# A change to a kernel

A Trainium2 kernel in raw Bass. Each change is traced through the code before it is run; then its result is given, and at the end why.

## The inputs

From the reference program:

~~~python
D_MODEL = 1024
BATCH = 1
SEQ = 256
DEPTH = 2
GRID_W = 64
CTX_LEN = 256
N_MIXERS = 2
N_ATTN_LAYERS = (DEPTH + N_MIXERS - 1) // N_MIXERS
N_LRU_LAYERS = DEPTH // N_MIXERS
HEAD_DIM = 64
N_HEADS = D_MODEL // HEAD_DIM
N_KV_HEADS = 4
GQA_GROUP = N_HEADS // N_KV_HEADS
WINDOW = 128
BLOCK = 128
ROPE_BASE = 10000.0
D_RNN = 1280
LRU_BLOCK_W = 256
N_LRU_BLOCKS = D_RNN // LRU_BLOCK_W
CONV_W = 4
CONV_LEFT = 2
LRU_C = 8.0
D_FF = 4 * D_MODEL
N_MOD = 6
EPS = 1e-6
NEG_INF = -1e30
DEPTH_2 = 1
N_Q_HEADS = 8
N_KV_HEADS_2 = 2
GQA_GROUP_2 = N_Q_HEADS // N_KV_HEADS_2
ATTN_W = N_Q_HEADS * HEAD_DIM
KV_W = N_KV_HEADS_2 * HEAD_DIM
Q_BLOCK = 128
ROPE_THETA = 10000.0
SSD_HEAD_DIM = 64
SSD_HEADS = 8
SSD_W = SSD_HEADS * SSD_HEAD_DIM
SSD_GROUPS = 2
HEADS_PER_GROUP = SSD_HEADS // SSD_GROUPS
D_STATE = 64
D_CONV = 7
CONV_CH = SSD_W + 2 * SSD_GROUPS * D_STATE
CHUNK = 128
SPLIT_SIZES = (ATTN_W, KV_W, KV_W, SSD_W, CONV_CH, 2 * SSD_HEADS, 2 * D_MODEL)
N_EXPERT_GROUPS = 4
def setup_inputs(seed=0):
    out = dict(first_inputs(seed))
    for name, value in second_inputs(seed + 1).items():
        if name != "x":
            out[name + "_2"] = value
    return out
def setup_inputs(seed=0):
    import zlib
    import numpy as np
    out = dict(_drawn_inputs(seed))
    spreads = {}
    factors = {'attn_sink': 8.0,
     'lru_conv_b': 2.769,
     'lru_b_a': 47.172,
     'lru_b_i': 23.423,
     'b_gate_2': 2.882,
     'q_norm_w_2': 8.0,
     'k_norm_w_2': 7.913,
     'conv_b_2': 3.245,
     'ssd_norm_w_2': 3.311,
     'b_router_group_2': 8.0,
     'b_router_expert_2': 20.876,
     'norm_ffn_w_2': 3.922}
    for name, (base, spread) in spreads.items():
        noise = np.random.default_rng([zlib.crc32(name.encode()), seed]).standard_normal(out[name].shape)
        drawn = base * np.exp(spread * noise) if base else spread * noise
        out[name] = __import__('jax').numpy.asarray(drawn.astype(out[name].dtype))
    for name, factor in factors.items():
        out[name] = (out[name] * factor).astype(out[name].dtype)
    return out
~~~

## The kernel

This version passes the check below. Parts that the changes do not touch are left out, as marked.

~~~python
import math
from contextlib import ExitStack
import numpy as np
import concourse.bass as bass
from concourse import mybir
from concourse.alu_op_type import AluOpType as ALU
ACT = mybir.ActivationFunctionType
F32 = mybir.dt.float32
F32R = mybir.dt.float32r
BF16 = mybir.dt.bfloat16
I32 = mybir.dt.int32
AX = mybir.AxisListType
ds = bass.ds
P = 128
D = 1024
KT = D // P
TX = 256
FF = 4096
HD = 64
# ... lines 20 to 22 left out
NSTAGE = 4
# ... lines 24 to 41 left out
        self.sem, self.psum = sem, psum
        self.uses = [0] * 8
        self.full = [0] * 8
        self.entry = {}
    def bank(self, key):
        return self.psum[self.entry[key]["b"]]
    def freed(self, key):
        e = self.entry[key]
        return f"bank{e['b']}_free", e["k"]
class Lane:
    def __init__(self, eng, name, plan):
        self.eng, self.name, self.plan, self.sem = eng, name, plan, plan.sem
# ... lines 54 to 63 left out
    def mark(self, name=None):
        name = name or self.name + "_step"
        c = self.count[name] = self.count.get(name, 0) + 1
        self.last = (name, Affine(c, self.per.get(name, 0), self.trips))
        return self.sem(name), 1
    def own(self):
        return self.at(*self.last)
    def bank_free(self, b):
        return self.at(f"bank{b}_free", Affine(self.plan.uses[b], self.uper.get(b, 0) if self.i is not None else 0))
    def take(self, key, b):
        k, per = self.plan.uses[b], self.uper.get(b, 0) if self.i is not None else 0
        self.plan.uses[b] += 1
        self.plan.entry[key] = {"b": b, "k": Affine(k + 1, per, self.trips)}
        return self.plan.psum[b]
    def fill(self, key):
        pair = self.mark(f"bank{self.plan.entry[key]['b']}_full")
        self.plan.entry[key]["full"] = self.last
        return pair
    def filled(self, key):
        return self.at(*self.plan.entry[key]["full"])
    def free(self, key):
        self.last = self.plan.freed(key)
        return self.sem(self.last[0]), 1
    def freed(self, key):
        return self.at(*self.plan.freed(key))
# ... lines 89 to 126 left out
def build(nc, x, c, ctx_in, c_ctx, ada_w, ada_b, norm_g, mlp_w1, mlp_w2, attn_w_qkv, attn_w_o, attn_sink,
          lru_w_in, lru_conv_w, lru_conv_b, lru_w_a, lru_b_a, lru_w_i, lru_b_i, lru_lam, lru_w_out,
          norm_mix_w_2, w_in_2, b_gate_2, q_norm_w_2, k_norm_w_2, w_attn_o_2, conv_w_2, conv_b_2,
# ... lines 130 to 132 left out
    with ExitStack() as stack:
        slab = {}
        def sb(name, shape, dt=F32):
            slab[name] = -(-nc.sbuf_base // 32) * 32
            return stack.enter_context(nc.sbuf_tensor(name, shape, dt))
        sems = {}
        def sem(name):
            if name not in sems:
                sems[name] = stack.enter_context(nc.semaphore(name))
            return sems[name]
        psum = [stack.enter_context(nc.psum_tensor(f"bank{b}", [P, 512], F32)) for b in range(8)]
        plan = Plan(sem, psum)
# ... lines 145 to 148 left out
        hhi = sb("act_hi", [P, KT, 512], F32R)
        hlo = sb("act_lo", [P, KT, 512], F32R)
        fhi = sb("ff_hi", [P, 4, 512], F32R)
        flo = sb("ff_lo", [P, 4, 512], F32R)
        RING_PAIRS = [(t, q) for q in (2, 3, 0, 1) for t in ("weights_hi", "weights_lo")]
        ada_in = [nc.alloc_sbuf_tensor_at(f"ada_rows_in{j}", [P, 2048], F32, offset=at)
                  for j, at in enumerate([slab["ff_hi"], slab["ff_lo"], slab["act_hi"], slab["act_hi"] + 8192,
# ... lines 156 to 162 stand in the diff
        ada_m = sb("ada_sums", [P, 512])
        params = sb("params", [P, 4, P])
        MC = sb("mod_cols", [P, 2, 6, KT, 2])
        ident = sb("ident", [P, P])
# ... lines 167 to 169 left out
        pick = sb("pick", [P, 8])
        colA = sb("col_scale", [P, KT, 2])
        colB = sb("col_shift", [P, KT, 2])
# ... lines 173 to 198 left out
        def alias(name, off, *shape):
            return nc.alloc_sbuf_tensor_at(name, [P, *shape], F32R, offset=slab["work"] + 4 * off)
# ... lines 201 to 205 left out
        def work(off, *shape):
            n = int(np.prod(shape))
            v = WORK[:, off:off + n]
            if len(shape) == 2:
                return v.rearrange("p (a b) -> p a b", a=shape[0])
            if len(shape) == 3:
                return v.rearrange("p (a b c) -> p a b c", a=shape[0], b=shape[1])
            return v
        ROWS = [
# ... lines 215 to 219 left out
            (1, 100, conv_b_2.rearrange("l (a b) -> (l a) b", b=P)),
            (2, 0, lru_conv_w.rearrange("l r (a b) -> (l r a) b", b=P)),
            (2, 40, lru_conv_b.rearrange("l (a b) -> (l a) b", b=P)),
# ... lines 223 to 231 stand in the diff
        def gain(layer, r):
            return GM[:, layer * 32 + r * 8:layer * 32 + r * 8 + 8]
        def unit_of(kind, *args):
            if kind == "kn":
                w, k, n = args
# ... lines 237 to 253 left out
        def late(ln, u):
            return ln.i is None and TOTAL[0] and u >= first_expert_unit()
# ... lines 256 to 263 left out
        def load_unit(sp, unit):
# ... lines 265 to 267 left out
            if late(sp, u):
                before = u - len(expert_stage)
                if before < first_expert_unit():
                    before = u - NSTAGE if slot < NSTAGE else -1
                if before >= 0:
                    sp.eng.wait_ge(sem("lo_ready"), before + 1)
            elif u >= NSTAGE:
                sp.eng.wait_ge(*sp.at("lo_ready", Affine(u - NSTAGE + 1, per)))
            dims, src = unit
            dst = landing(sp, u)[:]
            if len(dims) == 2:
                dst = dst.rearrange("p (a b) -> p a b", a=dims[0])
                sp.eng.dma_start(dst, src).then_inc(sem(f"stage{slot}_full"), 16)
            else:
                assert u in GATE_UNITS
                dst = dst.rearrange("p (a b c) -> p a b c", a=dims[0], b=dims[1])
                for a in range(2):
                    sp.eng.dma_start(dst[:, a], src[:, a]).then_inc(sem(f"stage{slot}_full"), 16)
# ... lines 286 to 296 left out
        def split_hi(act, n=1):
            for _ in range(n):
                u, per = act.unit, unit_step(act)
                if act.i is None and u >= CAP.get("act", TOTAL[0] - 12 * NEXP):
                    return
                if u >= NRING:
                    act.eng.wait_ge(*act.at(USED, Affine(u - NRING + 1, per)))
                act.eng.wait_ge(*act.at(*landed(act, u)))
                act.eng.activation(whi[u % NRING][:], landing(act, u)[:], ACT.Copy).then_inc(sem("hi_ready"), 1)
                act.unit += 1
        def split_lo(dve, n=1):
            for _ in range(n):
                u, per = dve.unit, unit_step(dve)
                if dve.i is None and u >= CAP.get("dve", TOTAL[0] - 12 * NEXP):
                    return
                if u >= NRING:
                    dve.eng.wait_ge(*dve.at(USED, Affine(u - NRING + 1, per)))
                dve.eng.wait_ge(*dve.at("hi_ready", Affine(u + 1, per)))
                dve.eng.tensor_tensor(wlo[u % NRING][:], landing(dve, u)[:],
                                      whi[u % NRING][:].bitcast(F32), ALU.subtract).then_inc(sem("lo_ready"), 1)
                dve.unit += 1
# ... lines 318 to 339 left out
        def norm_at(tag, what, n):
            return sem(f"norm_{what}"), n + (NORMS.index(tag) if what == "col" else 0)
        PAIRS, SINGLES = [(0, 1), (2, 3)], [(0,), (1,)]
        PARTS = {"n0b": PAIRS, "n1": PAIRS, "n1b": SINGLES, "n2": SINGLES, "n3": SINGLES}
# ... lines 344 to 352 left out
        def part_cols(tag, part):
            tiles = PARTS[tag][part]
# ... lines 355 to 361 left out
        def turn_pe(pe, tag, part, xn_of):
            tiles = PARTS[tag][part]
            per = KT // len(TURN_BANKS[tag][part])
            for d in range(KT):
# ... lines 366 to 369 left out
                for j, tt in enumerate(tiles):
                    if d == 0:
                        pe.eng.wait_ge(*tile_at(tag, "xn", tt))
                    m = pe.eng.transpose(ps[:, j * P:(j + 1) * P], xn_of(tt)[:, d * P:(d + 1) * P], ident[:])
                m.then_inc(*pe.mark("turned_pe"))
        def turn_act(act, tag, part, shift):
            cols, who = part_cols(tag, part), part if len(PARTS[tag][part]) == 2 else 0
            per = KT // len(TURN_BANKS[tag][part])
            for d in range(KT):
# ... lines 379 to 381 left out
                if not shift:
                    act.eng.activation(hhi[:, d, cols], ps, ACT.Copy,
                                       scale=colA[:, d, 0:1]).then_inc(*act.mark("turned_hi"))
                    continue
                act.eng.activation(hhi[:, d, cols], ps, ACT.Identity, scale=colA[:, d, who:who + 1],
                                   bias=colB[:, d, who:who + 1]).then_inc(*act.mark())
                if d >= 2:
                    act.eng.wait_ge(*turned_at(tag, "lo", part, d - 2))
                act.eng.activation(tbuf[:, d % 2, cols], ps, ACT.Identity, scale=colA[:, d, who:who + 1],
                                   bias=colB[:, d, who:who + 1]).then_inc(*act.mark("turned_hi"))
        def turn_dve(dve, tag, part, shift):
            cols = part_cols(tag, part)
            per = KT // len(TURN_BANKS[tag][part])
            for d in range(KT):
                dve.eng.wait_ge(*turned_at(tag, "hi", part, d if shift else d - d % per + per - 1))
# ... lines 397 to 404 left out
        def y_stats_act(act, tt, halves, name):
            for n, (ready, src, junk) in enumerate(halves):
                act.eng.wait_ge(*ready)
                act.eng.activation(junk, src, ACT.Square, accum_out=cc[:, 2 * tt + n:2 * tt + n + 1]).then_inc(
                    *act.mark("tile_y_square" if len(halves) == 2 else None))
            act.eng.wait_ge(*act.own())
            bias = cc[:, 28:29]
            if len(halves) == 2:
                bias = cc[:, 29:30]
                act.eng.activation(bias, cc[:, 2 * tt:2 * tt + 1], ACT.Identity, scale=1.0 / D,
                                   bias=cc[:, 28:29]).then_inc(*act.mark())
                act.eng.wait_ge(*act.own())
            last = 2 * tt + len(halves) - 1
            act.eng.activation(cc[:, 8 + tt:9 + tt], cc[:, last:last + 1], ACT.Sqrt, scale=1.0 / D,
                               bias=bias).then_inc(*act.mark("tile_" + name))
        def x_stats_act(act, tt, ready, junk):
# ... lines 421 to 423 left out
            act.eng.activation(cc[:, 20 + tt:21 + tt], cc[:, 16 + tt:17 + tt], ACT.Sqrt, scale=1.0 / D,
                               bias=cc[:, 28:29]).then_inc(*act.mark("tile_x_root"))
# ... lines 426 to 432 left out
        def xn_dve(dve, tag, tt, xn):
# ... lines 434 to 436 left out
            dve.eng.tensor_scalar(xn, XC[:, tt, :], cc[:, 24 + tt:25 + tt], None, ALU.mult).then_inc(*dve.mark("tile_xn"))
        def norm_act(act, tag, tiles, xn, shift, src_ready=None):
            for n, tt in enumerate(tiles):
                if src_ready:
                    act.eng.wait_ge(*src_ready(n))
                act.eng.activation(xn[:, n, :], XC[:, tt, :], ACT.Square,
# ... lines 443 to 467 stand in the diff
            dve.eng.tensor_scalar(ss[:, 0:n], ss[:, 0:n], 1.0 / D, EPS, ALU.mult, ALU.add).then_inc(*dve.mark("norm_ms"))
            dve.eng.wait_ge(*dve.own())
            dve.eng.wait_ge(*norm_at(tag, "sd", 1))
            dve.eng.reciprocal(ss[:, 4:4 + n], rstd[:, 0:n]).then_inc(*dve.mark())
# ... lines 472 to 495 stand in the diff
            return sum(ada_buf(j) == ada_buf(p) for j in range(p + 1) if (j < 8) == (p < 8))
        def ada_full(p):
            return f"ada_in{ada_buf(p)}_full" if p < 8 else f"ada_in{ada_buf(p)}_sp_full"
        def ada_before(p):
            return max([j for j in range(p) if ada_buf(j) == ada_buf(p)], default=None)
        def ring_before(p):
            pair = RING_PAIRS[ada_buf(p) - 6][1]
            return max(u for u in range(12) if u % NRING // 2 == pair) + 1
# ... lines 504 to 513 stand in the diff
        def ada_pe(pe, bank, n=1):
            for _ in range(n):
                p = pe.ada
                if p >= 48:
                    return
                pair, k = p // 8, p % 8
                if k == 0:
                    if plan.uses[bank]:
                        pe.eng.wait_ge(*pe.bank_free(bank))
                    pe.take(("ada", pair), bank)
                pe.eng.wait_ge(sem(ada_full(p)), 16 * ada_fills(p))
                for q in range(4):
                    m = pe.eng.matmul(psum[bank][32 * q:32 * q + 32, :], adastat[:, k, :],
                                      ada_in[ada_buf(p)][:, q * 512:q * 512 + 512], start=k == 0, stop=k == 7,
                                      skip_group_check=True)
                m.then_inc(sem("ada_used"), 1)
                if k == 7:
                    plan.entry[("ada", pair)]["full"] = ("ada_used", p + 1)
                pe.ada += 1
        def ada_cols_pe(pe, pair, bank):
            pe.eng.wait_ge(*pe.bank_free(bank))
            ps = pe.take(("ada", pair, "cols"), bank)
            for j in range(4):
                m = pe.eng.matmul(ps[:, 8 * j:8 * j + 8], ada_m[:, j * P:(j + 1) * P], pick[:, :],
                                  start=True, stop=True)
            m.then_inc(*pe.fill(("ada", pair, "cols")))
        def ada_act(act, pair):
# ... lines 541 to 543 left out
            act.eng.activation(ada_m[:], plan.bank(("ada", pair))[:], ACT.Copy).then_inc(*act.free(("ada", pair)))
        def ada_dve(dve, pair):
# ... lines 546 to 549 left out
            bias = params[:, 0, layer * 48 + m0 * 8:layer * 48 + m0 * 8 + 16].rearrange("p (q j) -> p q j", q=4)
# ... lines 551 to 608 left out
        def mlp_act(act, tag, ntt, nsplit):
            T = ntt * P
            for m in range(4):
# ... lines 612 to 615 left out
                act.eng.activation(tbuf[:, m % 2, 0:T], ps[:, 0:T], ACT.Relu).then_inc(*act.free((tag, "h", m)))
                act.eng.wait_ge(*act.own())
                act.eng.activation(fhi[:, m, 0:T], tbuf[:, m % 2, 0:T], ACT.Square).then_inc(*act.mark(tag + "_m"))
                split_hi(act, nsplit)
            split_hi(act, 4)
        def mlp_dve(dve, tag, ntt, Y, nsplit):
            T = ntt * P
            for m in range(4):
# ... lines 624 to 627 left out
                dve.eng.tensor_tensor(flo[:, m, 0:T], tbuf[:, m % 2, 0:T],
                                      fhi[:, m, 0:T].bitcast(F32), ALU.subtract).then_inc(*dve.mark(tag + "_f"))
# ... lines 630 to 669 left out
        def hidden_dve(dve, group, idx, m, cols):
# ... lines 671 to 674 left out
            dve.eng.tensor_tensor(flo[:, m, cols], tbuf[:, m % 2, cols], fhi[:, m, cols].bitcast(F32),
                                  ALU.subtract).then_inc(*dve.mark("ff_lo"))
# ... lines 677 to 745 left out
        FOUR, TWO = [0, 1, 2, 3], [0, 1]
# ... lines 747 to 751 left out
        xn0 = work(0, 4, D)
        xn = work(6144, 4, D)
# ... lines 754 to 770 left out
        R, I, SUM, GT = work(0, 4, 512), work(2048, 4, 512), work(5120, 10, TX), work(7680, 10, TX)
# ... lines 772 to 791 left out
        def rt(n, *shape):
            v = WORK[:, 7680 + 32 * n:7680 + 32 * n + int(np.prod(shape))]
            if len(shape) == 2:
                return v.rearrange("p (a b) -> p a b", a=shape[0])
            if len(shape) == 3:
                return v.rearrange("p (a b c) -> p a b c", a=shape[0], b=shape[1])
# ... lines 798 to 811 left out
        def slots(b):
            return (hhi, hlo, slice(TX + P * b, TX + P * b + P)) if b < 2 else (G3H, G3L, slice(0, P))
# ... lines 814 to 818 left out
        def small_loads(e):
            for a, n, src in ((0, 64, q_norm_w_2[0:1, :]), (64, 64, k_norm_w_2[0:1, :]),
# ... lines 821 to 823 left out
                e.dma_start(small[:, a:a + n], src.to_broadcast([P, n])).then_inc(sem("smalls"), 16)
            e.dma_start(wdt[:], w_in_2[0].rearrange("(k p) n -> p k n", p=P)[:, :, 2048:2064]).then_inc(
                sem("w_small"), 16)
            e.dma_start(wrt[:, :, 0:4], w_router_group_2[0].rearrange("(k p) n -> p k n", p=P)).then_inc(
                sem("w_small"), 16)
# ... lines 829 to 834 stand in the diff
                    if n == 0 and kq == 3:
                        sp.eng.dma_start(rope[:].rearrange("p a b c -> p (a b c)"), rope_tables).then_inc(sem("tables"), 16)
                        sp.eng.dma_start(sink[:], attn_sink[0:1, :].to_broadcast([P, 16])).then_inc(sem("sinks"), 16)
            small_loads(sp.eng)
            for n in range(2):
                for kq in range(4):
                    if n == 1 and kq == 0:
                        ada_load(sp.eng, 8, 48)
                    load_unit(sp, unit_of("kn", attn_w_o[0], 2 * kq, slice(n * 512, n * 512 + 512)))
            def mlp_units(layer, group):
                for what in MLP_ORDER:
                    if what[0] == "h":
                        load_unit(sp, unit_of("m", mlp_w1[layer], ds(group * 512 + int(what[1]) * P, P)))
                    elif what[0] == "y":
# ... lines 849 to 914 left out
            12 * NEXP,
        ))
# ... lines 917 to 935 stand in the diff
                    for tt in range(4):
                        b = (n % 2) * 4 + tt
# ... lines 938 to 943 left out
                        for kk in range(2):
                            k = 2 * kq + kk
                            if n == 0 and tt == 0:
                                t.wait_ge(*norm_at("n0", "h", k + 1))
                            m = three(pe, psum[b][:], wh[:, kk, :], wl[:, kk, :], hhi[:, k, tok], hlo[:, k, tok],
                                      k == 0, k == KT - 1, False)
# ... lines 950 to 955 stand in the diff
                        t.wait_ge(*pe.bank_free((n % 2) * 4 + tt))
                    ps = pe.take(("turn", n, tt), (n % 2) * 4 + tt)
                    t.wait_ge(*pe.freed(("qkv", n, tt)))
                    for j in range(4 if n < 2 else 2):
                        m = t.transpose(ps[:, j * P:(j + 1) * P], tm[:, tt, j * P:(j + 1) * P], ident[:])
                    m.then_inc(*pe.fill(("turn", n, tt)))
# ... lines 962 to 967 left out
            def scores(h):
                j, c, a, qt = HALVES[h]
                if h == 0:
                    t.wait_ge(sem("const"), 3)
                    for n in range(3):
                        for tt in range(4):
                            t.wait_ge(*pe.freed(("turn", n, tt)))
# ... lines 975 to 1590 left out
                scatter(2, 0)
                scatter(2, 1)
        @block.scalar
# ... lines 1594 to 1612 stand in the diff
                    ps = plan.bank(("qkv", n, tt))
                    if n:
                        s.wait_ge(*act.filled(("turn", n - 1, tt)))
                    if n < 2:
                        o = tm[:, tt, :].rearrange("p (j h e) -> p h j e", j=4, h=2)
                        i = s.activation(o, ps[:].rearrange("p (h j e) -> p h j e", h=2, j=4), ACT.Copy)
                    else:
                        s.activation(tm[:, tt, 0:256], ps[:, 0:256], ACT.Copy).then_inc(*act.mark())
                        i = s.activation(V[:, tt, :, :], ps[:, 256:512].rearrange("p (g e) -> p g e", g=4), ACT.Copy)
                    i.then_inc(*act.free(("qkv", n, tt)))
                    split_hi(act, 2)
            def turned_x(n):
                for tt in (0, 1):
                    s.wait_ge(*act.filled(("turn", n, tt)))
                    ps = plan.bank(("turn", n, tt))
                    dst = qT[:, 4 * n:4 * n + 4, tt * P:(tt + 1) * P] if n < 2 else kT[:, :, tt * P:(tt + 1) * P]
                    w = 4 if n < 2 else 2
                    s.activation(dst, ps[:, 0:w * P].rearrange("p (a b) -> p a b", a=w), ACT.Copy).then_inc(*act.free(("turn", n, tt)))
# ... lines 1631 to 1635 left out
            for h in range(33):
                if h < 32:
# ... lines 1638 to 1642 left out
                    for i in range(2):
                        s.wait_ge(*act.filled(("S", h, i)))
                        ps = plan.bank(("S", h, i))
                        s.activation(prob[h % 3][:, i, 0:nk], ps[:, 0:nk], ACT.Exp, bias=sm[:, 0, at + i:at + i + 1],
                                     scale=HD ** -0.5,
# ... lines 1648 to 1650 left out
                if h:
                    a = HALVES[h - 1][2]
                    for n in range(len(key_tiles(HALVES[h - 1][3])) // 2):
# ... lines 1654 to 1657 left out
                        s.activation(pT[:, 2 * n:2 * n + 2, a, :], ps[:].rearrange("p (k t) -> p k t", k=2),
                                     ACT.Copy).then_inc(*act.free(("PT", h - 1, n)))
                if h in ADA_TURN:
                    ada_act(act, ADA_TURN[h])
                if h == 28:
                    s.wait_ge(sem("ada_used"), 32)
                    CAP["act"] = 14
                    split_hi(act, 2)
                if h == 31:
                    s.wait_ge(sem("lam_abs"), 1)
                    s.activation(scr[:, 1, 0:20], scr[:, 0, 0:20], ACT.Exp, scale=-1.0).then_inc(*act.mark("lam_exp"))
            spread_act(act, "g0a", rows_a, 2)
            s.wait_ge(sem("ada_used"), 48)
# ... lines 1671 to 1686 left out
            s.wait_ge(*norm_at("n0b", "col", 1))
# ... lines 1688 to 1720 left out
            s.wait_ge(*norm_at("n1", "col", 1))
# ... lines 1722 to 1734 left out
            def lru_a(n):
                for m in (0, 1):
# ... lines 1737 to 1741 left out
                    s.activation(U[n % 2][:, m, :], ps[:], ACT.Identity, scale=params[:, 2, 20 + c:21 + c],
                                 bias=params[:, 2, 40 + c:41 + c]).then_inc(*act.mark("tap0"))
# ... lines 1744 to 1746 left out
            def lru_b(n):
                if n:
                    s.wait_ge(sem("lru_sum"), 2 * n)
                for kind, dst, col in (("a", R, 50), ("i", I, 70)):
                    for md in range(4):
# ... lines 1752 to 1754 left out
                        s.activation(dst[:, md, :], ps[:], ACT.Sigmoid,
                                     bias=params[:, 2, col + c:col + c + 1]).then_inc(*act.free((kind, n, md)))
                s.wait_ge(*act.own())
                s.wait_ge(sem("coef"), 1)
                for md in range(4):
                    c = (md % 2) * 10 + 2 * n + md // 2
                    s.activation(A[:, md, :], R[:, md, :], ACT.Exp, scale=coef[:, c:c + 1]).then_inc(*act.mark())
# ... lines 1762 to 1839 left out
            def xbc_tap(m):
                s.wait_ge(*act.filled(("xbc", m)))
                ps = plan.bank(("xbc", m))
                s.activation(xbt(m), ps[:, 0:TX], ACT.Identity, scale=params[:, 3, 18 + m:19 + m],
                             bias=params[:, 1, 100 + m:101 + m]).then_inc(*act.mark("tap0_2"))
# ... lines 1845 to 1860 left out
            for b in range(5):
# ... lines 1862 to 1869 left out
                for hh in range(4):
                    s.wait_ge(*act.filled(("S2", b, hh // 2)))
                    ps = plan.bank(("S2", b, hh // 2))
                    i = s.activation(prob2[:, hh, :], ps[:, (hh % 2) * 256:(hh % 2) * 256 + 256], ACT.Exp,
                                     bias=sm[:, 0, hh:hh + 1], scale=HD ** -0.5, accum_out=sm[:, 1, hh:hh + 1])
# ... lines 1875 to 1879 left out
                if b == 0:
                    s.wait_ge(sem("dt_abs"), 1)
                    s.activation(scr[:, 1, 0:32], scr[:, 0, 0:32], ACT.Exp, scale=-1.0).then_inc(*act.mark())
# ... lines 1883 to 1893 left out
            for tt in TWO:
                s.wait_ge(*act.filled(("xs", tt)))
                ps = plan.bank(("xs", tt))
                s.activation(xs[:, tt, :], ps[:], ACT.Copy).then_inc(*act.free(("xs", tt)))
# ... lines 1898 to 1912 left out
            for d in range(4):
# ... lines 1914 to 1917 left out
                s.activation(tbuf[:, d % 2, 0:TX], ps[:, 0:TX], ACT.Copy,
                             scale=params[:, 1, 96 + d:97 + d]).then_inc(*act.free(("turns", d)))
            split_hi(act, 4)
            for d in range(KT):
# ... lines 1922 to 1926 left out
                s.activation(tbuf[:, d % 2, 0:TX], ps[:, 0:TX], ACT.Copy).then_inc(*act.free(("turnm", d)))
# ... lines 1928 to 1930 left out
            s.wait_ge(*norm_at("n3", "col", 1))
            for part in range(2):
                turn_act(act, "n3", part, False)
            for tt in TWO:
                s.activation(XNH[:, tt, :], xn0[:, tt, :], ACT.Copy).then_inc(*act.mark("xn_hi"))
# ... lines 1936 to 1938 left out
            for d in range(KT):
                s.wait_ge(*act.filled(("gather", d)))
                ps = plan.bank(("gather", d))
                s.activation(hhi[:, d, TX:512], ps[:, 0:TX], ACT.Copy, scale=colA[:, d, 0:1]).then_inc(*act.mark())
                s.activation(G3H[:, d, :], ps[:, TX:384], ACT.Copy, scale=colA[:, d, 0:1]).then_inc(*act.mark("g_hi"))
                if d % 2:
                    split_hi(act, 1)
            for tt in TWO:
                s.wait_ge(*act.filled(("select", tt)))
                ps = plan.bank(("select", tt))
                s.activation(SELT[:, :, tt * P:tt * P + P], ps[:, 0:384].rearrange("p (b t) -> p b t", b=3),
                             ACT.Copy).then_inc(*act.free(("select", tt)))
            split_hi(act, 4)
            def expert_silu(p):
# ... lines 1953 to 1964 left out
                s.activation(tbuf[:, p % 2, :], ps[:], ACT.Silu).then_inc(*act.free(("h", p, 0)))
            def expert_hidden_hi(p):
                c0 = TX * (p % 2)
                if dense(p):
                    for half in range(2):
                        s.wait_ge(*act.freed(("h", p, 1, half)))
                        s.activation(fhi[:, 2 * half:2 * half + 2, c0:c0 + TX],
                                     silu_buf[:, half, :].rearrange("p (m t) -> p m t", m=2),
                                     ACT.Copy).then_inc(*act.mark("e_hi"))
# ... lines 1974 to 1976 left out
                s.activation(fhi[:, :, c0:c0 + P], ps[:].rearrange("p (f t) -> p f t", f=4),
                             ACT.Copy).then_inc(*act.mark("e_hi"))
            def block_hi(b):
                for n in range(2):
# ... lines 1981 to 1984 left out
                    s.activation(Yhl[:, 2 * (b % 2), n * 512:n * 512 + 512], ps[:], ACT.Copy).then_inc(*act.mark("y_hi"))
# ... lines 1986 to 1996 left out
        def _(v):
            dve = Lane(v, "dve", plan)
            def cols(layer, first, gain_row, name):
                for w in range(2):
                    v.scalar_tensor_tensor(out=colA[:, :, w], in0=MC[:, layer, first + 1, :, w], scalar=1.0,
                                           in1=gain(layer, gain_row), op0=ALU.add, op1=ALU.mult).then_inc(*dve.mark())
                v.tensor_copy(colB[:], MC[:, layer, first, :, :]).then_inc(*dve.mark(name))
# ... lines 2004 to 2026 left out
            v.memset(adastat[:], 0.0).then_inc(*dve.mark())
            v.wait_ge(*dve.own())
# ... lines 2029 to 2040 stand in the diff
                h4 = heads // 2 if heads == 8 else heads
                if heads == 8:
                    o = dst.rearrange("p (j h e) -> p h j e", j=4, h=2)
                    i0 = src.rearrange("p (h j e) -> p h j e", h=2, j=4)
                    cb = cosb.unsqueeze(1).unsqueeze(1).to_broadcast([P, 2, 4, HD])
                    t2 = tmp.rearrange("p (h j e) -> p h j e", h=2, j=4)
                else:
                    o = dst.rearrange("p (j e) -> p j e", j=heads)
                    i0 = src.rearrange("p (j e) -> p j e", j=heads)
# ... lines 2050 to 2052 left out
                sw = src.rearrange("p (h s a e) -> p h s a e", h=heads, s=2, a=2)
# ... lines 2054 to 2060 left out
            def keep_x(n):
                for tt in (0, 1):
                    v.wait_ge(*dve.filled(("qkv", n, tt)))
                    ps = plan.bank(("qkv", n, tt))
                    if n:
                        v.wait_ge(*dve.filled(("turn", n - 1, tt)))
                    heads = 8 if n < 2 else 4
                    i = swap_rope(ps, tt, n, heads, tm[:, tt, 0:heads * 64], tbuf[:, tt, 0:heads * 64])
# ... lines 2069 to 2073 left out
            def turned_ctx(n):
                for tt in (2, 3):
                    v.wait_ge(*dve.filled(("turn", n, tt)))
# ... lines 2077 to 2079 left out
                    v.tensor_copy(dst, ps[:, 0:w * P].rearrange("p (a b) -> p a b", a=w)).then_inc(*dve.free(("turn", n, tt)))
# ... lines 2081 to 2094 left out
            for h in range(34):
# ... lines 2096 to 2124 left out
                if h >= 3 and h % 2:
# ... lines 2126 to 2131 left out
                    v.tensor_copy(hhi[:, chunks, tok], ov).then_inc(*dve.mark())
                    v.wait_ge(*dve.own())
                    v.tensor_tensor(hlo[:, chunks, tok], ov, hhi[:, chunks, tok].bitcast(F32),
                                    ALU.subtract).then_inc(*dve.free(("O", b)))
# ... lines 2136 to 2184 left out
            for hi, w, lo in ((wdt_hi, wdt, wdt_lo), (wrt_hi, wrt, wrt_lo)):
                v.tensor_copy(hi[:], w[:]).then_inc(*dve.mark())
                v.wait_ge(*dve.own())
                v.tensor_tensor(lo[:], w[:], hi[:].bitcast(F32), ALU.subtract).then_inc(*dve.mark())
# ... lines 2189 to 2227 left out
            def conv_taps(ps, dst, col, taps, centre, seqs, key):
                src = ps[:, 0:seqs * TX].rearrange("p (s t) -> p s t", s=seqs)
# ... lines 2230 to 2537 left out
            for n in range(2):
                for tt in TWO:
                    v.wait_ge(*dve.filled(("so", n, tt)))
                    ps = plan.bank(("so", n, tt))
                    src = gt2[:, tt, D + n * 512:D + n * 512 + 512]
# ... lines 2543 to 2642 left out
            v.tensor_tensor(logit[:, :, 4], f2, f1, ALU.subtract).then_inc(*dve.mark("r_logit"))
# ... lines 2644 to 2664 left out
            for d in range(KT):
                v.wait_ge(sem("g_hi"), d + 1)
                ps = plan.bank(("gather", d))
                v.scalar_tensor_tensor(out=hlo[:, d, TX:512], in0=ps[:, 0:TX], scalar=colA[:, d, 0:1],
                                       in1=hhi[:, d, TX:512].bitcast(F32), op0=ALU.mult,
                                       op1=ALU.subtract).then_inc(*dve.mark())
                v.scalar_tensor_tensor(out=G3L[:, d, :], in0=ps[:, TX:384], scalar=colA[:, d, 0:1],
                                       in1=G3H[:, d, :].bitcast(F32), op0=ALU.mult,
                                       op1=ALU.subtract).then_inc(*dve.free(("gather", d)))
# ... lines 2674 to 2695 left out
            def expert_hidden_lo(p):
                c0 = TX * (p % 2)
                if dense(p):
                    for half in range(2):
                        v.wait_ge(sem("e_hi"), hidden_count(p - 1) + half + 1)
                        ms = slice(2 * half, 2 * half + 2)
                        v.tensor_tensor(flo[:, ms, c0:c0 + TX], silu_buf[:, half, :].rearrange("p (m t) -> p m t", m=2),
                                        fhi[:, ms, c0:c0 + TX].bitcast(F32), ALU.subtract).then_inc(*dve.mark("e_f"))
# ... lines 2704 to 2706 left out
                v.tensor_tensor(flo[:, :, c0:c0 + P], ps[:].rearrange("p (f t) -> p f t", f=4),
                                fhi[:, :, c0:c0 + P].bitcast(F32), ALU.subtract).then_inc(*dve.free(("T", p)))
# ... lines 2709 to 2717 left out
            def block_lo(b):
                for n in range(2):
# ... lines 2720 to 2722 left out
                    v.tensor_tensor(Yhl[:, 2 * (b % 2) + 1, at], ps[:], Yhl[:, 2 * (b % 2), at].bitcast(F32),
                                    ALU.subtract).then_inc(*dve.free(("y", b, n)))
# ... lines 2725 to 2758 left out
        def _(g):
            pool = Lane(g, "pool", plan)
            g.memset(prow, 0.0).then_inc(*pool.mark("prow_zero"))
            g.memset(ident[:], 0.0).then_inc(*pool.mark())
            g.wait_ge(*pool.own())
# ... lines 2764 to 2770 stand in the diff
            g.wait_ge(*pool.own())
            pv = pick[:].rearrange("p (q w) -> p q w", q=4)
            g.affine_select(out=pv, in_=pv, compare_op=ALU.not_equal, fill=1.0, base=0,
                            pattern=[[-32, 4], [-1, 2]], channel_multiplier=1).then_inc(*pool.mark("pick"))
# ... lines 2775 to 2777 left out
            g.affine_select(out=band[:, 0, :], in_=band[:, 0, :], compare_op=ALU.is_ge, fill=NEG, base=0,
                            pattern=[[-1, P]], channel_multiplier=1).then_inc(*pool.mark())
            g.wait_ge(*pool.own())
# ... lines 2781 to 2787 stand in the diff
                            pattern=[[-1, 4]], channel_multiplier=1).then_inc(*pool.mark())
            g.wait_ge(*pool.own())
            g.affine_select(out=bias_pick[:], in_=bias_pick[:], compare_op=ALU.not_equal, fill=1.0, base=-32,
# ... lines 2791 to 2812 left out
            e.dma_start(XC[:, 0:2, :], x_v).then_inc(sem("x_in"), 16)
# ... lines 2814 to 2853 left out
    for i, (shape, dtype) in enumerate(_OUTS):
# ... lines 2855 to 2860 left out
~~~

## The check

Each version is built for the chip and then run in the instruction-level simulator with its race detector on. The run must end, and the outputs must be finite and agree with the reference within bounds. A version can fail by a data race, a semaphore race, a deadlock, NaN or inf, wrong values, a read of memory that it has not written, or a refusal by the build. The simulator fills memory that was never written with NaN and refuses most reads of bytes that still belong to an earlier tile. The race detector takes semaphore waits and drains, with what follows from them, as order. Queue order serves between TensorE's matmuls and transposes, except in the row-tile case below; on another engine it does not order a compute instruction's write after an earlier compute instruction's read, whatever the distance. It also counts as data races, when nothing orders them, two engines on one PSUM bank and 32-partition quadrant, reads included; two matmuls from different row tiles of one tiling mode into one bank and quadrant; and two Pool instructions in which different Q7 cores both read or both write the same 16 partitions, the cores being counted from each operand's start partition. A wait on an engine's compute instruction covers its earlier compute instructions. Most reads of SBUF or PSUM bytes last written under another tensor's name are refused, padding included.

## Change 1, to the kernel above

~~~diff
--- before.py
+++ after.py
@@ -156,7 +156,7 @@
                                           slab["act_lo"], slab["act_lo"] + 8192]
                                          + [slab[f"{t}{2 * q}"] for t, q in RING_PAIRS])]
         assert all(slab[f"{t}{2 * q + 1}"] == slab[f"{t}{2 * q}"] + 4096 for t, q in RING_PAIRS)
-        ADA_BUF = [0, 1, 2, 3, 4, 5, 0, 1] + 3 * [0, 1, 6, 7, 8, 9, 10, 11, 12, 13] + [0, 1, 8, 9, 10, 11, 12, 13, 0, 1]
+        ADA_BUF = [0, 1, 2, 3, 4, 5, 6, 7] + 3 * [0, 1, 6, 7, 8, 9, 10, 11, 12, 13] + [0, 1, 8, 9, 10, 11, 12, 13, 0, 1]
         WORK = sb("work", [P, 11264])
         tbuf = sb("turn", [P, 2, 512])
         adastat = sb("ada_stat", [P, KT, 32])
@@ -223,9 +223,11 @@
             (2, 50, lru_b_a.rearrange("l r (a b) -> (l r a) b", b=P)),
             (2, 70, lru_b_i.rearrange("l r (a b) -> (l r a) b", b=P)),
             (2, 90, lru_lam.rearrange("l r (a b) -> (l r a) b", b=P)),
-            (3, 0, conv_w_2.rearrange("l r (a b) -> (l r a) b", b=P)),
+        ]
+        ROWS_C = [
             (3, 42, c.rearrange("l (a b) -> (l a) b", b=P)),
             (3, 50, c_ctx.rearrange("(a b) -> a b", b=P)),
+            (3, 0, conv_w_2.rearrange("l r (a b) -> (l r a) b", b=P)),
         ]
         prow = work(0, 4, P)
         GM = params[:, 1, :]
@@ -443,25 +445,6 @@
                                    accum_out=ss[:, n:n + 1]).then_inc(*act.mark("norm_ss"))
             act.eng.wait_ge(*norm_at(tag, "ms", 1))
             act.eng.activation(rstd[:, 0:len(tiles)], ss[:, 0:len(tiles)], ACT.Sqrt).then_inc(*act.mark("norm_sd"))
-        def norm_act2(act, tag, tiles, shift, two):
-            width = 128 * len(tiles)
-            for d in range(KT):
-                act.eng.wait_ge(*act.filled((tag, "turn", d)))
-                ps = plan.bank((tag, "turn", d))
-                if d >= 2:
-                    act.eng.wait_ge(*norm_at(tag, "h", d - 1))
-                if two:
-                    for w in range(2):
-                        i = act.eng.activation(tbuf[:, d % 2, w * 256:w * 256 + 256], ps[:, w * 256:w * 256 + 256],
-                                               ACT.Identity, scale=colA[:, d, w:w + 1], bias=colB[:, d, w:w + 1])
-                        if w == 0:
-                            i.then_inc(*act.mark())
-                elif shift:
-                    i = act.eng.activation(tbuf[:, d % 2, 0:width], ps[:, 0:width], ACT.Identity,
-                                           scale=colA[:, d, 0:1], bias=colB[:, d, 0:1])
-                else:
-                    i = act.eng.activation(tbuf[:, d % 2, 0:width], ps[:, 0:width], ACT.Copy, scale=colA[:, d, 0:1])
-                i.then_inc(*act.free((tag, "turn", d)))
         def norm_dve(dve, tag, tiles, xn):
             n = len(tiles)
             dve.eng.wait_ge(*norm_at(tag, "ss", n))
@@ -472,24 +455,6 @@
             dve.eng.wait_ge(*dve.own())
             for j, tt in enumerate(tiles):
                 dve.eng.tensor_scalar(xn[:, j, :], XC[:, tt, :], ss[:, 4 + j:5 + j], None, ALU.mult).then_inc(*dve.mark("norm_xn"))
-        def norm_dve2(dve, tag, tiles):
-            width = 128 * len(tiles)
-            for d in range(KT):
-                dve.eng.wait_ge(*dve.freed((tag, "turn", d)))
-                dve.eng.tensor_copy(hhi[:, d, 0:width], tbuf[:, d % 2, 0:width]).then_inc(*dve.mark())
-                dve.eng.wait_ge(*dve.own())
-                dve.eng.tensor_tensor(hlo[:, d, 0:width], tbuf[:, d % 2, 0:width],
-                                      hhi[:, d, 0:width].bitcast(F32), ALU.subtract).then_inc(*dve.mark("norm_h"))
-        def norm_pe(pe, tag, tiles, xn):
-            for d in range(KT):
-                if plan.uses[6 + d % 2]:
-                    pe.eng.wait_ge(*pe.bank_free(6 + d % 2))
-                ps = pe.take((tag, "turn", d), 6 + d % 2)
-                for j in range(len(tiles)):
-                    if d == 0:
-                        pe.eng.wait_ge(*norm_at(tag, "xn", j + 1))
-                    m = pe.eng.transpose(ps[:, j * P:(j + 1) * P], xn[:, j, d * P:(d + 1) * P], ident[:])
-                m.then_inc(*pe.fill((tag, "turn", d)))
         def ada_buf(p):
             return ADA_BUF[p]
         def ada_fills(p):
@@ -504,10 +469,11 @@
         def ada_load(g, first, end):
             for p in range(first, end):
                 pair, k = p // 8, p % 8
-                if ada_before(p) is not None:
-                    g.wait_ge(sem("ada_used"), ada_before(p) + 1)
-                elif ada_buf(p) >= 6:
+                before = ada_before(p)
+                if p >= 8 and ada_buf(p) >= 6 and (before is None or before < 8):
                     g.wait_ge(sem(USED), ring_before(p))
+                elif before is not None:
+                    g.wait_ge(sem("ada_used"), before + 1)
                 g.dma_start(ada_in[ada_buf(p)][:], ada_w[pair // 3, k * P:(k + 1) * P,
                                                          (pair % 3) * 2048:(pair % 3) * 2048 + 2048]).then_inc(
                     sem(ada_full(p)), 16)
@@ -829,6 +795,7 @@
             e.dma_start(wrt[:, :, 4:20], w_router_expert_2[0].rearrange("(k p) n -> p k n", p=P)).then_inc(
                 sem("w_small"), 16)
         def stream_sp(sp):
+            ada_load(sp.eng, 5, 8)
             for n in range(3):
                 for kq in range(4):
                     load_unit(sp, unit_of("kn", attn_w_qkv[0], 2 * kq, slice(n * 512, n * 512 + 512)))
@@ -917,19 +884,31 @@
         @block.tensor
         def _(t):
             pe = Lane(t, "pe", plan)
+            def first_turns(d0, d1):
+                for d in range(d0, d1):
+                    if plan.uses[4 + d % 4]:
+                        t.wait_ge(*pe.bank_free(4 + d % 4))
+                    ps = pe.take(("n0", "turn", d), 4 + d % 4)
+                    for j in range(4):
+                        if d == 0:
+                            t.wait_ge(*norm_at("n0", "xn", j + 1))
+                        m = t.transpose(ps[:, j * P:(j + 1) * P], xn0[:, j, d * P:(d + 1) * P], ident[:])
+                    m.then_inc(*pe.fill(("n0", "turn", d)))
+            t.wait_ge(sem("rows_c"), 16 * len(ROWS_C))
+            t.wait_ge(sem("const"), 1)
+            ps = pe.take("params_c", 0)
+            t.transpose(ps[:, 0:P], prow[:, 3, :], ident[:]).then_inc(*pe.fill("params_c"))
+            t.wait_ge(sem("stat"), 1)
+            t.wait_ge(sem("pick"), 1)
+            ada_pe(pe, 1, 5)
+            first_turns(0, 4)
             t.wait_ge(sem("rows"), 16 * len(ROWS))
-            t.wait_ge(sem("const"), 1)
-            if plan.uses[0]:
-                t.wait_ge(*pe.bank_free(0))
-            ps = pe.take("params", 0)
-            for n in range(4):
+            ps = pe.take("params", 2)
+            for n in range(3):
                 m = t.transpose(ps[:, n * P:(n + 1) * P], prow[:, n, :], ident[:])
             m.then_inc(*pe.fill("params"))
-            t.wait_ge(sem("stat"), 1)
-            t.wait_ge(sem("pick"), 1)
-            ada_pe(pe, 1, 8)
+            ada_pe(pe, 1, 3)
             ada_cols_pe(pe, 0, 1)
-            norm_pe(pe, "n0", FOUR, xn0)
             def qkv(n):
                 for kq in range(4):
                     wh, wl = unit_begin(pe, (2, 512))
@@ -950,6 +929,8 @@
                         if kq == 3 and tt < 3:
                             m.then_inc(*pe.fill(key))
                     unit_end(pe, m, ("qkv", n, 3) if kq == 3 else None)
+                    if n == 0 and kq < 2:
+                        first_turns(4 + 2 * kq, 6 + 2 * kq)
             def turn_qk(n):
                 for tt in range(4):
                     if plan.uses[(n % 2) * 4 + tt]:
@@ -1594,19 +1575,34 @@
         def _(s):
             act = Lane(s, "act", plan)
             s.wait_ge(sem("prow_zero"), 1)
+            for tile, r, src in ROWS_C:
+                s.dma_start(prow[r:r + src.shape[0], tile, :], src).then_inc(sem("rows_c"), 16)
             for tile, r, src in ROWS:
                 s.dma_start(prow[r:r + src.shape[0], tile, :], src).then_inc(sem("rows"), 16)
-            s.wait_ge(*act.filled("params"))
-            ps = plan.bank("params")
-            s.activation(params[:].rearrange("p a b -> p (a b)"), ps[:], ACT.Copy).then_inc(*act.free("params"))
+            s.wait_ge(*act.filled("params_c"))
+            s.activation(params[:, 3, :], plan.bank("params_c")[:, 0:P], ACT.Copy).then_inc(*act.free("params_c"))
             s.wait_ge(*act.own())
             s.activation(zc[:], params[:, 3, 42:58], ACT.Silu).then_inc(*act.mark("silu_c"))
             norm_act(act, "n0", FOUR, xn0, True, lambda n: (sem(("x_in", "ctx_in")[n // 2]), 16))
-            split_hi(act, 4)
+            s.wait_ge(*act.filled("params"))
+            s.activation(params[:, 0:3, :].rearrange("p a b -> p (a b)"), plan.bank("params")[:, 0:3 * P],
+                         ACT.Copy).then_inc(*act.free("params"))
             ada_act(act, 0)
+            split_hi(act, 1)
             s.wait_ge(*norm_at("n0", "col", 1))
-            norm_act2(act, "n0", FOUR, True, True)
-            split_hi(act, 2)
+            for d in range(KT):
+                s.wait_ge(*act.filled(("n0", "turn", d)))
+                ps = plan.bank(("n0", "turn", d))
+                if d >= 2:
+                    s.wait_ge(*norm_at("n0", "h", d - 1))
+                for w in range(2):
+                    i = s.activation(tbuf[:, d % 2, w * 256:w * 256 + 256], ps[:, w * 256:w * 256 + 256], ACT.Identity,
+                                     scale=colA[:, d, w:w + 1], bias=colB[:, d, w:w + 1])
+                    if w == 0:
+                        i.then_inc(*act.mark())
+                i.then_inc(*act.free(("n0", "turn", d)))
+                if d % 2:
+                    split_hi(act, 1 if d < 7 else 2)
             def keep_ctx(n):
                 for tt in (2, 3):
                     s.wait_ge(*act.filled(("qkv", n, tt)))
@@ -2029,12 +2025,19 @@
             v.wait_ge(sem("silu_c"), 1)
             v.tensor_copy(adastat[:, :, 0:2], zc[:].rearrange("p (w k) -> p k w", w=2)).then_inc(*dve.mark("stat"))
             norm_dve(dve, "n0", FOUR, xn0)
-            split_lo(dve, 4)
+            v.wait_ge(*dve.freed("params"))
             ada_dve(dve, 0)
             v.wait_ge(*dve.own())
             cols(0, 0, 0, "norm_col")
-            norm_dve2(dve, "n0", FOUR)
-            split_lo(dve, 2)
+            split_lo(dve, 1)
+            for d in range(KT):
+                v.wait_ge(*dve.freed(("n0", "turn", d)))
+                v.tensor_copy(hhi[:, d, :], tbuf[:, d % 2, :]).then_inc(*dve.mark())
+                v.wait_ge(*dve.own())
+                v.tensor_tensor(hlo[:, d, :], tbuf[:, d % 2, :], hhi[:, d, :].bitcast(F32),
+                                ALU.subtract).then_inc(*dve.mark("norm_h"))
+                if d % 2:
+                    split_lo(dve, 1 if d < 7 else 2)
             def swap_rope(ps, tt, n, heads, dst, tmp):
                 cosb, sinb = rope[:, tt, 0, :], rope[:, tt, 1, :]
                 src = ps[:, 0:heads * 64]
@@ -2764,7 +2767,7 @@
             g.affine_select(out=ident[:], in_=ident[:], compare_op=ALU.not_equal, fill=1.0, base=0,
                             pattern=[[-1, P]], channel_multiplier=1).then_inc(*pool.mark("const"))
             g.wait_ge(*pool.own())
-            ada_load(g, 0, 6)
+            ada_load(g, 0, 5)
             g.tensor_copy(identb[:], ident[:]).then_inc(*pool.mark("const"))
             g.wait_ge(*pool.own())
             g.memset(pick[:], 0.0).then_inc(*pool.mark())
@@ -2781,7 +2784,6 @@
             g.affine_select(out=band[:, 1, :], in_=band[:, 1, :], compare_op=ALU.is_ge, fill=NEG, base=0,
                             pattern=[[1, P]], channel_multiplier=-1).then_inc(*pool.mark("const"))
             g.wait_ge(*pool.own())
-            ada_load(g, 6, 8)
             g.memset(bias_pick[:], 0.0).then_inc(*pool.mark())
             g.wait_ge(*pool.own())
             g.affine_select(out=bias_pick[:], in_=bias_pick[:], compare_op=ALU.not_equal, fill=1.0, base=0,
~~~

### Trace

1. The hunks in order.
- `ADA_BUF`: pieces 6 and 7 move from buffers 0, 1 to buffers 6, 7.
- `ROWS` loses its tile 3 entries, which form `ROWS_C` (`c`, `c_ctx`, `conv_w_2`).
- `norm_act2`, `norm_dve2` and `norm_pe` are removed.
- `ada_load`: the test for the `USED` wait is rewritten. `stream_sp` begins with `ada_load(sp.eng, 5, 8)`.
- PE: `first_turns` on banks 4 to 7; "params_c" on bank 0 from `prow` tile 3; ada 5 pieces, turns 0 to 3, then "params" on bank 2 from `prow` tiles 0 to 2, ada 3 pieces. Turns 4 to 7 go inside `qkv(0)`.
- ACT: two groups of row DMAs (`rows_c`, `rows`), a copy of tile 3, `norm_act`, a copy of tiles 0 to 2, `ada_act`, the n0 loop with splits.
- DVE: waits on the freed "params", then an n0 loop with splits 1+1+1+1+2.
- Pool: `ada_load(g, 0, 5)`, and `ada_load(g, 6, 8)` goes.

2. Buffers 6 and 7. `RING_PAIRS` starts with `("weights_hi", 2)` and `("weights_lo", 2)`, so buffer 6 covers whi 4 and 5, and buffer 7 covers wlo 4 and 5. Can a split overwrite pieces 6 or 7 before PE reads them? ACT splits unit 0 after `ada_act`, units 1, 2, 3 at d = 1, 3, 5, and units 4, 5 at d = 7. The loop sits behind `norm_at("n0", "col", 1)`, which DVE's `cols` gives after `ada_dve`. That needs the column matmuls, which PE issues after all eight pieces. A wait on PE covers its earlier instructions, so the overwrite is ordered. DVE's split_lo of unit 4 comes later on the same chain.

3. Fill counts. `ada_fills(p)` for p below 8 is now 1 for every piece, and `ada_in5_full` to `ada_in7_full` each get one DMA of 16. Pieces from 8 on use `_sp_full` names. No two DMAs share a count.

4. The new branch in `ada_load`. For p = 6: `p >= 8` is false and before is None, so nothing is waited for, as a first fill allows. p = 8: buffer 0, before = 0, wait `ada_used` 1; PE has then read buffer 0's only earlier piece. p = 10: buffer 6, before = 6, below 8, so wait `USED` at `ring_before` = 5 + 1 = 6. PE's use of unit 5 comes after its read of piece 6, so both old contents are covered. p = 20: before = 10, wait `ada_used` 11. The list has 8 + 30 + 10 = 48 entries. `stream_sp` starts with three DMAs without waits, so it cannot block there.

5. Cycles. PE needs `rows_c`, then `stat`. ACT gives the "params_c" copy and `silu_c`, DVE gives `stat`, PE runs pieces 0 to 4. `first_turns(0, 4)` needs xn 1 to 4, which come from `norm_act` and `norm_dve`, neither waiting on PE work beyond "params_c". Then "params" on bank 2 and pieces 5 to 7 follow. `qkv(0)` at kq = 0 needs h 1 and 2 and unit 0, all from turns 0, 1 and the first split. Turns 4, 5 follow kq = 0 and reuse banks 4, 5 after `bank_free`; turns 6, 7 follow kq = 1. kq = 2 needs h 5, 6, from turns 4, 5 already issued. kq = 3 needs 7, 8, from turns 6, 7. No cycle appears among the printed lines.

6. Banks. "params_c" takes 0, ada 1, "params" 2, turns 4 to 7; `qkv(0)` uses b = 0 to 3. The `bank_free` waits at the start of `qkv` are among lines left out. On banks 0 and 2 the accesses before them are freed by `act.free("params_c")` and `act.free("params")`. In any case the n0 h values depend on `ada_act` after both ACT copies, and PE waits for h 1 before the first qkv matmul. So banks 0 and 2 are ordered.

7. The rows in SBUF. `prow = work(0, 4, P)` is `WORK[:, 0:512]`: tile 0 at columns 0 to 127, tile 1 at 128 to 255, tile 2 at 256 to 383, tile 3 at 384 to 511. `xn0 = work(0, 4, D)` is `WORK[:, 0:4096]`, and `xn0[:, 0, :]` is columns 0 to 1023. The two overlap over all of `prow`. Who writes `xn0` first, and is that behind the row traffic?

`norm_act(act, "n0", FOUR, xn0, ...)` with n = 0 executes `act.eng.activation(xn[:, n, :], XC[:, tt, :], ACT.Square, ...)`, a write of columns 0 to 1023. Before the change ACT had done `s.wait_ge(*act.filled("params"))`. PE fills that after `t.wait_ge(sem("rows"), 16 * len(ROWS))` and after the transposes of all four tiles, so both the row DMAs and their reads were finished.

8. After the change, ACT's waits before that Square are `act.filled("params_c")`, its own step, and `x_in`. "params_c" follows `t.wait_ge(sem("rows_c"), 16 * len(ROWS_C))` and reads tile 3 only. The `ROWS` DMAs increment `rows`, a different semaphore, and the only printed wait on it is PE's, after `first_turns(0, 4)`. Does issue from ACT's own queue order them? No: the Trainium skill's DMA page gives the completion semaphore as the ordering a kernel has, and issue does not mean the data has landed. Do the `rows_c` DMAs, issued earlier, cover the later ones? They say nothing about them. `x_in` belongs to another DMA and covers nothing either.

So the DMA write of, for example, `conv_b_2` into `prow` tile 1 (columns 128 to 255) and ACT's Square write of columns 0 to 1023 hit the same bytes with no order between them. This holds on every schedule.

9. What follows past that point. `norm_dve` then writes `xn0[:, 0, :]` with the normalised row, also with no wait on `rows`. A late row DMA would corrupt xn0 before `first_turns` reads it. PE's transpose of `prow[:, 0]` to `prow[:, 2]` comes after its waits on xn 1 to 4, so with early DMAs it reads normalised x in place of the gains and biases. The parameters would be finite but wrong. Names do not matter here, since both views are of `WORK`.

10. Remaining places. DVE's `v.wait_ge(*dve.freed("params"))` precedes `ada_dve`, which reads `params[:, 0, ...]`; the write is ordered. The conditions vector is read from `params[:, 3, 42:58]` after `act.own()`. The tbuf parity reuse at d >= 2 waits h = d - 1, which covers DVE's reads of d - 2. Unit totals stay 6 on both ACT and DVE, as in the old 4 + 2.

11. Weighing. The ring buffers, counts and PE order close. The early `norm_act` drops the wait that kept `xn0` off `prow`: the `ROWS` DMAs and the ACT Square (then the DVE xn write) are unordered writes of the same SBUF bytes, certain on any schedule. Wrong parameter values would follow behind it, but the race detector is met first. The forecast is a data race in the shared work columns.

Verdict before the run: it fails with a data race (chance of passing: 3 in 100).

### Result

The version failed with a data race.

~~~text
RaceCondition: Single-core race (core 0)
WRITE(work) without proper synchronization with prior op WRITE(work) that updates rows to 16, but this WRITE only waited on rows >= 0. The prior op is SDMA packets on HWDGE queue of Activation (qActDynamicHW) engines 0,1,2,3,4,5,6,7,8,9,10,11,12,13,14,15 (#3 on engine 0).
Prior Instruction I-8013 : ACT DMACopy out=[dt.float32@work_set:[[11264, 96], [1, 128]]] in=[dt.float32@in_ada_b_dram_set:[[128, 96], [1, 128]]] queue=qActDynamicHW mode=Copy oob_is_err=True cce_op=AluOpType.bypass single_packet=False ant_dge_precooked=True  update:S[rows]+=16
Current Instruction I-8029 : ACT Activation wait:S[x_in]>=16 out=[dt.float32@work_set:[[11264, 128], [1, 1024]], dt.float32@sum_sq_set:[[8, 128], [1, 1]]] in=[dt.float32@x_and_ctx_set:[[4096, 128], [1, 1024]], 0, 1, 0] func=ActivationFunctionType.Square  update:S[norm_ss]++1
~~~

## Trying a fix

Steps 7 and 8 found this: I-8013 is a `ROWS` DMA updating `rows`; I-8029 is the `norm_act` Square, waiting only on `x_in`. Waiting for the `prow` reads would deadlock, since "params" follows `first_turns(0, 4)`; disjoint bytes keep the order, and columns 4096 to 4607 clear `xn0`.

~~~diff
--- before.py
+++ after.py
@@ -230,5 +230,5 @@
             (3, 0, conv_w_2.rearrange("l r (a b) -> (l r a) b", b=P)),
         ]
-        prow = work(0, 4, P)
+        prow = work(4096, 4, P)
         GM = params[:, 1, :]
         def gain(layer, r):
~~~

`prow` then occupies columns 4096 to 4607, past `xn0` and before `xn`, so neither the Square nor the DVE write of `xn0` touches the rows, and PE transposes intact parameters. Tiles written after `qkv(0)` follow the parameter copy through `ada_dve` and the h waits. The risk is a left-out early use of those columns, such as a memset or load without waits, or another hidden fault; neither seems likely. Chance of passing: 82 in 100.

The patched version passed the check.

The run confirms that disjoint columns remove the overlap; it tests the simulator's order only, as the patched version was not run on a chip. That columns 4096 to 4607 are free early on rested on left-out lines, as the forecast granted, and the pass bears it out. The patch cures the fault, adds no wait and gives up no part of the change.

## Why change 1 failed

The rule that decides the case is that issue of a DMA shows nothing of its landing: the Trainium skill's DMA page gives only the full completion increment as proof. Before the change, ACT's wait on `act.filled("params")` ahead of `norm_act` protected these lines, as PE filled it after `rows` and all four transposes.

A chip could be harmed as well, by a corrupted `xn0` or by wrong parameters, depending on when the row DMAs land (not run).

The trace in hindsight. The forecast was right. Step 7 found the overlap and step 8 decided it; the run's message names the `ada_b` rows where the trace took `conv_b_2` as an example.

Step 8 is incomplete where it says "ACT's waits before that Square are `act.filled("params_c")`, its own step, and `x_in`". `s.wait_ge(sem("prow_zero"), 1)` comes earlier too, but it covers only Pool's memset.

The further damage in step 9 comes from the same overlap, and the patched version does not have it. Its pass also settles, for the simulator, the doubts over ring buffers, fill counts, cycles and banks. Step 6 noted that the `bank_free` lines in `qkv` are left out and closed on the data chain; step 4's value of 6 takes `NRING` as 8, which is not printed.

To carry over. When a change splits one load group into two semaphores and lets an engine go on after the first, check every buffer that aliases the landing area of the second group, for its first writer as well as its readers.
